# A change to a kernel

A Trainium2 kernel in raw Bass. Each change is traced through the code before it is run; then its result is given, and at the end why.

## The inputs

From the reference program:

~~~python
D_MODEL = 1024
BATCH = 1
SEQ = 512
DEPTH = 2
DEC_BATCH = 8
DEC_SEQ = 8
PAST_LEN = 2048
PAGE_SIZE = 128
N_MIXERS = 2
N_MLA_LAYERS = (DEPTH + N_MIXERS - 1) // N_MIXERS
N_SSM_LAYERS = DEPTH // N_MIXERS
N_HEADS = 16
D_NOPE = 64
D_ROPE = 32
D_V = 64
Q_LORA = 512
KV_LORA = 256
ROPE_THETA = 10000.0
Q_BLOCK = 128
D_IN_MLA = Q_LORA + KV_LORA + D_ROPE
GROUP_SIZE = 16
N_GROUPS = D_MODEL // GROUP_SIZE
STATE_DIM = 64
DT_MIN = 1e-3
DT_MAX = 1e-1
D_FF = 4 * D_MODEL
EPS = 1e-6
kernel_name = "hybrid_mla_s5_decoder_step"
~~~

The reference program's inputs, by name, type and shape:

~~~text
x_prompt: float32 [1, 512, 1024]
x_sample: float32 [8, 8, 1024]
cache_ckv: float32 [1, 160, 128, 256]
cache_kpe: float32 [1, 160, 128, 32]
state_ssm_re: float32 [1, 8, 64, 64]
state_ssm_im: float32 [1, 8, 64, 64]
page_table: int32 [8, 16]
norm_mix: float32 [2, 1024]
norm_mlp: float32 [2, 1024]
norm_final: float32 [1024]
mla_w_in: float32 [1, 1024, 800]
mla_q_norm: float32 [1, 512]
mla_kv_norm: float32 [1, 256]
mla_w_q_up: float32 [1, 512, 1536]
mla_w_kv_up: float32 [1, 256, 2048]
mla_w_o: float32 [1, 1024, 1024]
ssm_a_re: float32 [1, 64, 64]
ssm_a_im: float32 [1, 64, 64]
ssm_log_dt: float32 [1, 64]
ssm_b_re: float32 [1, 64, 64, 16]
ssm_b_im: float32 [1, 64, 64, 16]
ssm_c_re: float32 [1, 64, 16, 64]
ssm_c_im: float32 [1, 64, 16, 64]
ssm_d: float32 [1, 1024]
ssm_w_glu: float32 [1, 1024, 2048]
mlp_w1: float32 [2, 1024, 4096]
mlp_w2: float32 [2, 4096, 1024]
~~~

## The kernel

This version passes the check below. Parts that the changes do not touch are left out, as marked.

~~~python
from contextlib import ExitStack
import math
import concourse.bass as bass
# ... lines 4 to 9 stand in the diff
ds = bass.ds
P = 128
D = 1024
KT = D // P
SEQ, DEC_B, DEC_Q = 512, 8, 8
NS = DEC_B * DEC_Q
N = SEQ + NS
HALF = N // 2
HEADS, NOPE, ROPE, DV = 16, 64, 32, 64
QL_D, KV_D = 512, 256
# ... lines 20 to 22 left out
BLK = SEQ // P
PAGES, PAGE = 16, 128
PAST = PAGES * PAGE
FF = 4 * D
EPS = 1e-6
NEG = -1e30
GROUPS, GS, ST = 64, 16, 64
GP = GROUPS // 2
T = 8
# ... lines 32 to 38 stand in the diff
class Tally:
    def __init__(self, sem):
        self.sem, self.n, self.i, self.stride, self.k = sem, 0, None, 0, 0
    def add(self, k=1):
# ... lines 43 to 56 left out
def build(nc, I, O):
    ctx = ExitStack()
    with ctx:
        def sb(name, shape, dt=F32):
# ... lines 61 to 71 stand in the diff
        ropeq = sb("ropeq", [P, N])
        ropek = sb("ropek", [P, N])
        cmask = sb("cmask", [P, P])
        nmask = sb("nmask", [P, DEC_Q])
        vecs = sb("vecs", [P, VROWS])
        sq = sb("sq", [P, 2, N])
# ... lines 78 to 80 left out
        tmpa = sb("tmpa", [P, 2, N])
# ... lines 82 to 84 left out
        offset = [0]
# ... lines 86 to 106 left out
        offset[0] = mark
        SW = PAST + DEC_Q
        S = view(2 * SW).rearrange("p (a n) -> p a n", a=2)
        PT = view(PAST).rearrange("p (g n) -> p g n", g=PAGES)
        PTN = view(P)
        cT = view(2 * 2 * 256).rearrange("p (a r n) -> p a r n", a=2, r=2)
        kpT = view(2 * 256).rearrange("p (a n) -> p a n", a=2)
# ... lines 114 to 125 stand in the diff
        PW = view(20 * GP).rearrange("p (a q) -> p a q", a=20)
# ... lines 127 to 133 left out
        offset[0] = 0
# ... lines 135 to 138 left out
        offset[0] = 0
        view = in_arena
        U = view(GROUPS * NC).rearrange("p (g c) -> p g c", g=GROUPS)
# ... lines 142 to 148 stand in the diff
        bank23 = ctx.enter_context(nc.psum_tensor("bank23", [P, 2, 512], F32))
        bank45 = ctx.enter_context(nc.psum_tensor("bank45", [P, 2, 512], F32))
        bank6 = ctx.enter_context(nc.psum_tensor("bank6", [P, 512], F32))
        bank7 = ctx.enter_context(nc.psum_tensor("bank7", [P, 512], F32))
        pair = [bank01, bank23]
# ... lines 154 to 160 left out
        x_in = sem("x_in")
# ... lines 162 to 169 stand in the diff
        sq_used = sem("sq_used")
# ... lines 171 to 173 left out
        h_ready = sem("h_ready")
        z_ready = sem("z_ready")
# ... lines 176 to 194 left out
        dt_done, dt_sb, ov_done, ol_sb, olt_done, olt_sb = (
            sem("dt_done"), sem("dt_sb"), sem("ov_done"), sem("ol_sb"), sem("olt_done"), sem("olt_sb"))
        wkvf_in, os_done, os_sb = sem("wkvf_in"), sem("os_done"), sem("os_sb")
# ... lines 198 to 201 left out
        hd_out, u_in, mi_zero, mi_in, bst_in, cs_in, h0_in = (
            sem("hd_out"), sem("u_in"), sem("mi_zero"), sem("mi_in"), sem("bst_in"), sem("cs_in"),
# ... lines 204 to 206 left out
        yc_done, yc_sb, yb_done, yb_sb, g_sb = (sem("yc_done"), sem("yc_sb"), sem("yb_done"),
                                                sem("yb_sb"), sem("g_sb"))
# ... lines 209 to 237 stand in the diff
        w_o = I["mla_w_o"][0].rearrange("(k p) n -> p k n", p=P)
        w_glu = I["ssm_w_glu"][0].rearrange("(k p) n -> p k n", p=P)
        w_up = [I["mlp_w1"][i].rearrange("(k p) n -> p k n", p=P) for i in range(2)]
        w_down = [I["mlp_w2"][i].rearrange("(k p) n -> p k n", p=P) for i in range(2)]
        def col(w, k0, m):
            return w[:, k0:k0 + 8, m * P:(m + 1) * P] if isinstance(m, int) else w[:, k0:k0 + 8, ds(m * P, P)]
        def apart(eng):
            eng.sem_inc(waited, 1)
# ... lines 246 to 253 stand in the diff
            sp.dma_start(cmask[:, :], I["c_cmask"]).then_inc(const_in, 16)
# ... lines 255 to 263 left out
            sp.dma_start(ptab[:, :], I["page_table"].rearrange("a b -> (a b)").rearrange("(o n) -> o n", o=1))\
# ... lines 265 to 276 stand in the diff
            sp.dma_start(nat[0:GP, 2, 0:2], I["ssm_log_dt"][0].rearrange("(q a) -> q a", a=2)).then_inc(s5_in, 16)
            for a, part in enumerate(("re", "im")):
                sp.dma_start(Bn[:, a, :, :], I[f"ssm_b_{part}"][0].rearrange("g p i -> (g p) i")
# ... lines 280 to 285 stand in the diff
                for h in range(2):
                    sp.dma_start(wq[:, :, h, 0:HD], w_qup[:, :, ds(p * (2 * HD) + h * HD, HD)]).then_inc(hw_in, 16)
                for r in range(2):
                    for c in range(2):
                        sp.dma_start(wkv[:, r, c, :, :],
                                     w_kvup[:, r, ds(p * (2 * P), 2 * P)].rearrange("p (h c n) -> p c h n", h=2, c=2)
                                     [:, c]).then_inc(hw_in, 16)
            with sp.Fori(0, PAIRS) as p:
# ... lines 294 to 299 stand in the diff
                    for g in range(PAGES):
                        r = sp.value_load(ptab[0:1, ds(i * (2 * PAGES) + (par * PAGES + g), 1)],
                                          min_val=0, max_val=I["cache_ckv"].shape[1] - 1)
                        sp.dma_start(pages[:, par, g, :], I["cache_ckv"][0][ds(r, 1)].rearrange("o p n -> (o p) n"))\
# ... lines 304 to 336 stand in the diff
                sp.dma_start(h0n[:, 2 * a:2 * a + 2, :],
# ... lines 338 to 340 left out
            for r in range(T):
                sp.dma_start(U[GS * r:GS * r + GS, :, :],
# ... lines 343 to 357 stand in the diff
                apart(pool)
                pool.dma_start(BSTD[:, :, ds(c * QC, QC), :], bstc[:, :, :, :]).then_inc(prep_out, 16)
                pool.wait_ge(ca_ready, c + 1 + CREDIT)
                apart(pool)
# ... lines 362 to 365 left out
                apart(pool)
                pool.dma_start(KD.rearrange("g i n -> i g n")[:, ds(c * (2 * QC), 2 * QC), :],
# ... lines 368 to 373 stand in the diff
                .then_inc(out_sem, 16)
# ... lines 375 to 388 left out
            with pool.Fori(0, DEC_B // 2) as i:
                for par in range(2):
                    pool.wait_ge(sc_done, i * 18 + CREDIT)
                    apart(pool)
# ... lines 393 to 400 stand in the diff
                pool.dma_start(MI[GS * r:GS * r + GS, :, GS * s:P],
                               KD.rearrange("g i n -> i g n")[:, :, 0:P - GS * s]).then_inc(mi_in, 16)
            for k in range(KT):
                pool.wait_ge(h_ready, H_MIX1 + k + 1)
                pool.dma_start(HDR[k * P:(k + 1) * P].rearrange("p s c -> p (s c)"), hT[:, k, :]).then_inc(hd_out, 16)
            pool.wait_ge(f_sb, 2)
            for a, part in enumerate(("re", "im")):
                pool.dma_start(O[f"sample_ssm_{part}"][0].rearrange("b g p -> (b g p)")
                               .rearrange("(t m n) -> m t n", m=P, n=P),
# ... lines 410 to 415 stand in the diff
                rows = P if j < BLK else NS
                pool.dma_start(dst, arena[0:rows, (j % 2) * D:(j % 2) * D + D]).then_inc(y_out[j % 2], 16)
# ... lines 418 to 421 left out
        def _(pe):
# ... lines 423 to 450 left out
            with pe.Fori(0, GP // QC) as c:
# ... lines 452 to 460 left out
                for half in range(2):
                    for q in range(QC):
                        for a in range(2):
                            rows = slice(64 * half, 64 * half + 64)
# ... lines 465 to 468 left out
            def sum_squares(n, q_end):
                pe.wait_ge(sq_used, q_end)
                for a in range(2):
# ... lines 472 to 492 stand in the diff
            pe.wait_ge(h_ready, H_CKV + 2)
# ... lines 494 to 639 left out
            pe.wait_ge(olt_sb, DEC_B + CREDIT)
            pe.wait_ge(wkvf_in, 16)
            for h in range(HEADS):
                for r in range(2):
                    ins = pe.matmul(bank01[64 * (h % 2):64 * (h % 2) + 64, 0, (h // 2) * NS:(h // 2 + 1) * NS],
                                    wkvf[:, r, h * P + NOPE:(h + 1) * P],
# ... lines 646 to 690 stand in the diff
            for a in range(2):
# ... lines 692 to 740 left out
            for k in range(KT):
# ... lines 742 to 761 stand in the diff
                rows = P if j < BLK else NS
                for k in range(KT):
                    if j == 0:
                        pe.wait_ge(h_ready, H_FIN + k + 1)
                    ins = transpose(pair[j % 2][0:rows, k // 4, (k % 4) * P:(k % 4 + 1) * P],
                                    hT[:, k, j * P:j * P + rows])
                ins.then_inc(tile_done, 1)
        @block.scalar
        def _(act):
# ... lines 771 to 806 left out
            with act.Fori(0, GP // QC) as c:
                act.wait_ge(yt_done, c + 1)
                act.wait_ge(prep_left, c + CREDIT)
                copy(bstc.rearrange("p a q n -> p a (q n)"), bank01[:, :, :]).then_inc(yt_sb, 1)
# ... lines 811 to 821 stand in the diff
                copy(halves(cqT[:, m, :] if m < 4 else ckvT[:, m - 4, :]), src).then_inc(tile_free, 1)
            root(1)
            root(2)
            for j in range(BLK):
                act.wait_ge(nat_done, j + 1)
                copy(ckvNat[:, j // 2, j % 2, :], pair[j % 2][:, 0, 0:KV_D])
                copy(kpeNat[:, j, :], pair[j % 2][:, 0, KV_D:KV_D + ROPE]).then_inc(nat_sb, 1)
# ... lines 829 to 871 left out
            with act.Fori(0, DEC_B // 2) as i:
# ... lines 873 to 884 left out
                for par in range(2):
                    act.wait_ge(ov_done, i * 2 + par + CREDIT)
                    for j in range(5):
                        act.wait_ge(dt_done, i * 10 + (par * 5 + j + 1) + CREDIT)
                        bank = [bank6, bank7][j % 2]
                        if j < 4:
                            copy(PT[:, 4 * j:4 * j + 4, :].rearrange("p g n -> p (g n)"), bank[:, :]).then_inc(dt_sb, 1)
                        else:
# ... lines 893 to 919 stand in the diff
                act.wait_ge(xs_done, j + 1)
                src = bank01[:, j % 2, 0:n * 2 * NC].rearrange("p (q a c) -> p q a c", q=n, a=2)
                copy(Z[:, 1:PC, :, 3 * j:3 * j + n].rearrange("p c a q -> p q a c"), src[:, :, :, 0:PC - 1])
                copy(XF[:, :, :, 3 * j:3 * j + n].rearrange("p c a q -> p q a c"), src[:, :, :, PC - 1:NC])\
                    .then_inc(xs_sb, 1)
            def chunk_outputs(k):
                act.wait_ge(yc_done, k + 1)
# ... lines 927 to 934 left out
            copy(tmpa[:, 1, 0:512], bank7[:, :]).then_inc(f_sb, 1)
            copy(sq[0:GP, 0, 0:2 * P], bank6[0:GP, 0:2 * P]).then_inc(f_sb, 1)
            for k in range(KT):
                if k + 1 < KT:
# ... lines 939 to 947 stand in the diff
                    .then_inc(sig_ready, 1)
                act.wait_ge(x_new, m + 1)
# ... lines 950 to 961 stand in the diff
                    .then_inc(tile_free, 1)
        @block.vector
        def _(dve):
            for s in (ql_sb, olt_sb, ca_ready, z_ready):
                dve.sem_inc(s, CREDIT)
# ... lines 967 to 973 left out
            def clear_acc():
                own(dve.memset(acc[:, :], 0.0))
                settle()
            def add_square(n, place):
                dve.wait_ge(sq_ready, n + 1)
                dve.wait_ge(sq_used, n)
                tt(acc[:, :], acc[:, :], sq[:, place, :], ALU.add).then_inc(sq_used, 1)
            def norm(n, width, tiles, src, dst, v, by_token=False):
# ... lines 982 to 986 left out
                for k in range(tiles):
                    out, x, r = dst[:, k, :], src[:, k, :], rstd[:, :]
                    if by_token:
                        out = out.rearrange("p (s c) -> p s c", s=T)
                        x = x.rearrange("p (c s) -> p s c", s=T)
# ... lines 992 to 997 stand in the diff
# ... lines 998 to 1101 left out
                step.leave(GP // QC)
# ... lines 1103 to 1117 stand in the diff
                .then_inc(tile_free, 1)
            settle()
            dve.wait_ge(tile_free, T_B)
# ... lines 1121 to 1170 left out
            with dve.Fori(0, DEC_B // 2) as i:
# ... lines 1172 to 1184 left out
                for par in range(2):
# ... lines 1186 to 1188 left out
                    dve.wait_ge(ov_done, i * 2 + (par + 1) + CREDIT)
# ... lines 1190 to 1192 left out
                    dve.wait_ge(olt_done, i * 2 + (par + 1) + CREDIT)
# ... lines 1194 to 1216 stand in the diff
            dve.tensor_copy(Z[:, PC:NC, :, :].rearrange("p b a q -> p a b q"),
                            bank6[:, :].rearrange("p (a b q) -> p a b q", a=2, b=DEC_B)).then_inc(h0_sb, 1)
# ... lines 1219 to 1253 left out
            for k in range(KT):
                dve.wait_ge(yb_done, k + 1)
                dve.scalar_tensor_tensor(out=halves(hT[:, k, :]), in0=halves(hT[:, k, :]),
                                         scalar=vecs[:, V_D + k:V_D + k + 1], in1=bank45[:, :, 0:HALF],
                                         op0=ALU.mult, op1=ALU.add).then_inc(yb_sb, 1)
# ... lines 1259 to 1264 stand in the diff
                x = xT[:, m, :].rearrange("p (c s) -> p s c", s=T)
# ... lines 1266 to 1273 stand in the diff
        "mla_w_kv_up", "mla_w_o", "ssm_a_re", "ssm_a_im", "ssm_log_dt", "ssm_b_re", "ssm_b_im", "ssm_c_re",
        "ssm_c_im", "ssm_d", "ssm_w_glu", "mlp_w1", "mlp_w2"]
_OUTS = [("y_prompt", (1, SEQ, D)), ("y_sample", (DEC_B, DEC_Q, D)),
# ... lines 1277 to 1282 left out
    half = ROPE // 2
# ... lines 1284 to 1301 left out
    arrays, ins, outs = {}, {}, {}
# ... lines 1303 to 1305 left out
        ins[name] = nc.dram_tensor(f"in_{name}", a.shape, mybir.dt.from_np(a.dtype), kind="ExternalInput").ap()
    for name, shape in _OUTS:
# ... lines 1308 to 1311 left out
~~~

## The check

Each version is built for the chip and then run in the instruction-level simulator with its race detector on. The run must end, and the outputs must be finite and agree with the reference within bounds. A version can fail by a data race, a semaphore race, a deadlock, NaN or inf, wrong values, a read of memory that it has not written, or a refusal by the build. The simulator fills memory that was never written with NaN and refuses most reads of bytes that still belong to an earlier tile.

## Change 1, to the kernel above

~~~diff
--- before.py
+++ after.py
@@ -4,6 +4,7 @@
 from concourse import mybir
 from concourse.alu_op_type import AluOpType as ALU
 F32 = mybir.dt.float32
+F32R = mybir.dt.float32r
 I32 = mybir.dt.int32
 ACT = mybir.ActivationFunctionType
 AX = mybir.AxisListType
@@ -32,7 +33,10 @@
 NC = N // T
 PC = SEQ // T
 QC = 4
-SLOTS = 8
+RAW = 4
+CUT = 2
+HI, LO = 0, 1
+PASSES = ((HI, (HI, LO)), (LO, (HI,)))
 V_MIX, V_MLP, V_FIN, V_Q, V_KV, V_D = 0, 16, 32, 40, 44, 46
 VROWS = 54
 CREDIT = 1
@@ -61,11 +65,16 @@
             return ctx.enter_context(nc.sbuf_tensor(name, shape, dt))
         def sem(name):
             return ctx.enter_context(nc.semaphore(name))
+        def sb_with_parts(name, shape, parts_shape, parts_dt):
+            base = (nc.sbuf_base + 31) // 32 * 32
+            whole = sb(name, shape)
+            return whole, nc.alloc_sbuf_tensor_at(name + "_parts", parts_shape, parts_dt, offset=base)
+        arena, zR = sb_with_parts("arena", [P, 18432], [P, FF // P // 2, 2, N], F32R)
+        side, hR = sb_with_parts("side", [P, 2 * KT * N], [P, KT, 2, N], F32R)
         xT = sb("xT", [P, KT, N])
         hT = sb("hT", [P, KT, N])
-        wring = sb("wring", [P, SLOTS, 8, P])
-        arena = sb("arena", [P, 18432])
-        side = sb("side", [P, 8192])
+        wraw = sb("wraw", [P, RAW, 8, P])
+        wR = sb("wR", [P, CUT, 2, 8, P], F32R)
         yblk = sb("yblk", [P, 2, T, P])
         ident = sb("ident", [P, P])
         ones = sb("ones", [P, P])
@@ -114,12 +123,12 @@
         QLb = view(2 * 256).rearrange("p (a r n) -> p a r n", a=2, r=2)
         QPb = view(2 * P).rearrange("p (a n) -> p a n", a=2)
         OLn = view(256)
-        pages = side[:, :].rearrange("p (a g n) -> p a g n", a=2, g=PAGES)
+        pages = side[:, 0:8192].rearrange("p (a g n) -> p a g n", a=2, g=PAGES)
         kpeN = sq[:, 0, 0:NS]
         kpeNat = sq[:, 1, 0:(BLK + 1) * ROPE].rearrange("p (t n) -> p t n", n=ROPE)
         ckvNat = tmpa[:, :, 0:512].rearrange("p a (t n) -> p a t n", t=2)
-        wkvf = wring[:, 0:4, :, :].rearrange("p a k n -> p (a k n)").rearrange("p (r n) -> p r n", r=2)
-        zT = arena[:, :].rearrange("p (m n) -> p m n", m=FF // P)
+        wkvf = wraw[:, 0:4, :, :].rearrange("p a k n -> p (a k n)").rearrange("p (r n) -> p r n", r=2)
+        hid = sq
         offset[0] = 0
         xnat = view((BLK + 1) * D).rearrange("p (t n) -> p t n", n=D)
         nat = view(30 * P).rearrange("p (a n) -> p a n", a=30)
@@ -142,7 +151,7 @@
         Z = view(NC * 2 * GP).rearrange("p (c a q) -> p c a q", a=2, q=GP)
         XF = view((DEC_B + 1) * 2 * GP).rearrange("p (c a q) -> p c a q", a=2, q=GP)
         BC = view(2 * GP * P).rearrange("p (a q n) -> p a q n", a=2, q=GP)
-        MI = side[:, :].rearrange("p (g n) -> p g n", g=GROUPS)
+        MI = side[:, 0:8192].rearrange("p (g n) -> p g n", g=GROUPS)
         h0n = yblk[:, 0, 0:4, :]
         XG = tmpa[:, 0, :].rearrange("p (a c q) -> p a c q", a=2, q=GP)
         bank01 = ctx.enter_context(nc.psum_tensor("bank01", [P, 2, 512], F32))
@@ -162,8 +171,12 @@
         s5_in = sem("s5_in")
         vec_done = sem("vec_done")
         vec_sb = sem("vec_sb")
-        w_loaded = [sem(f"w_loaded{s}") for s in range(SLOTS)]
-        w_used = [sem(f"w_used{s}") for s in range(SLOTS)]
+        w_loaded = [sem(f"w_loaded{s}") for s in range(RAW)]
+        w_hi = sem("w_hi")
+        w_lo = sem("w_lo")
+        blk_done = sem("blk_done")
+        h_hi, h_lo = sem("h_hi"), sem("h_lo")
+        z_hi, z_lo = sem("z_hi"), sem("z_lo")
         tile_done = sem("tile_done")
         tile_free = sem("tile_free")
         sq_ready = sem("sq_ready")
@@ -209,29 +222,34 @@
         f_ready, f_done, f_sb = sem("f_ready"), sem("f_done"), sem("f_sb")
         out_sem, aprep = sem("out_sem"), sem("aprep")
         y_out = [sem("y_out0"), sem("y_out1")]
-        base_a = [0] * 8
-        base_b = [1] * 7 + [0]
-        base = [b + 1 for b in base_b]
-        stages = {}
-        for name, blocks in (("up0", 32), ("down0", 32), ("glu", 16), ("up1", 32), ("down1", 32)):
-            stages[name] = list(base)
-            base = [b + blocks // 8 for b in base]
+        B_A = 0
+        B_B = B_A + 7
+        B_MLP = [B_B + 8, B_B + 8 + 64 + 16]
+        B_GLU = B_MLP[0] + 64
+        B_END = B_MLP[1] + 64
         T_X, T_A = 0, 8
         T_B = T_A + 7
-        T_UP0 = T_B + 8
-        T_DN0 = T_UP0 + 32
-        T_GLU = T_DN0 + 8
-        T_UP1 = T_GLU + 16
-        T_DN1 = T_UP1 + 32
-        T_OUT = T_DN1 + 8
+        T_MLP = [T_B + 8, T_B + 8 + 48 + 16]
+        T_GLU = T_MLP[0] + 48
+        T_OUT = T_MLP[1] + 48
+        R_A, R_B, R_MLP, R_GLU, R_END = 0, 8, [16, 32], 24, 40
         Q_MIX0, Q_CQ, Q_CKV, Q_MLP0, Q_MIX1, Q_MLP1, Q_FIN, Q_END = 0, 8, 12, 14, 22, 30, 38, 46
         H_MIX0, H_CQ, H_CKV, H_MLP0, H_MIX1, H_MLP1, H_FIN = 0, 8, 12, 14, 22, 30, 38
+        def loads(n, raw):
+            extra = 32 if raw == 6 % RAW else 0
+            if isinstance(n, int):
+                return 16 * (n // RAW + 1) + (extra if n >= 6 else 0)
+            return n * (16 // RAW) + (16 - (16 // RAW) * raw + extra)
         def halves(t):
             return t.rearrange("p (a n) -> p a n", a=2)
         def row(t, m):
             if isinstance(m, int):
                 return t[:, m, :]
             return t[:, ds(m, 1), :].rearrange("p o n -> p (o n)")
+        def part_of(t, m, which):
+            if isinstance(m, int):
+                return t[:, m, which, :]
+            return t[:, ds(m, 1), which, :].rearrange("p o n -> p (o n)")
         w_in = I["mla_w_in"][0].rearrange("(k p) n -> p k n", p=P)
         w_qup = I["mla_w_q_up"][0].rearrange("(k p) n -> p k n", p=P)
         w_kvup = I["mla_w_kv_up"][0].rearrange("(r p) n -> p r n", p=P)
@@ -246,8 +264,11 @@
         block = ctx.enter_context(nc.Block())
         @block.sync
         def _(sp):
-            def load_block(slot, src):
-                sp.dma_start(wring[:, slot, :, :], src).then_inc(w_loaded[slot], 16)
+            def load_block(n, src, slot=None):
+                slot = n % RAW if slot is None else slot
+                sp.wait_ge(w_hi, n - RAW + 1)
+                sp.wait_ge(w_lo, n - RAW + 1)
+                sp.dma_start(wraw[:, slot, :, :], src).then_inc(w_loaded[slot], 16)
             sp.dma_start(ident[:, :], I["c_ident"]).then_inc(const_in, 16)
             sp.dma_start(ropeq[64:128, :], I["c_ropeq"]).then_inc(const_in, 16)
             sp.dma_start(ropek[64:128, :], I["c_ropek"]).then_inc(const_in, 16)
@@ -265,12 +286,8 @@
                 .then_inc(tab_in, 16)
             sp.dma_start(xnat[:, 0:BLK, :], I["x_prompt"][0].rearrange("(t p) n -> p t n", p=P)).then_inc(x_in, 16)
             sp.dma_start(xnat[0:NS, BLK, :], I["x_sample"].rearrange("b q n -> (b q) n")).then_inc(x_in, 16)
-            for m in range(6):
-                load_block(m, col(w_in, 0, m))
-            c0 = QL_D + KV_D
-            sp.dma_start(wring[:, 6, :, 64:96], w_in[:, :, c0:c0 + 32]).then_inc(w_loaded[6], 16)
-            sp.dma_start(wring[:, 6, :, 96:112], w_in[:, :, c0 + 16:c0 + 32]).then_inc(w_loaded[6], 16)
-            sp.dma_start(wring[:, 6, :, 112:128], w_in[:, :, c0:c0 + 16]).then_inc(w_loaded[6], 16)
+            for m in range(4):
+                sp.dma_start(wraw[:, m, :, :], col(w_in, 0, m)).then_inc(w_loaded[m], 16)
             flat = lambda a: a[0].rearrange("g p -> (g p)").rearrange("(q n) -> q n", n=P)
             sp.dma_start(nat[0:GP, 0, :], flat(I["ssm_a_re"])).then_inc(s5_in, 16)
             sp.dma_start(nat[0:GP, 1, :], flat(I["ssm_a_im"])).then_inc(s5_in, 16)
@@ -280,6 +297,14 @@
                              .rearrange("(q n) i -> n q i", n=P)).then_inc(s5_in, 16)
                 sp.dma_start(Cn[:, a, :, :], I[f"ssm_c_{part}"][0].rearrange("g o p -> (g o) p")
                              .rearrange("(t m) p -> m t p", m=P)).then_inc(s5_in, 16)
+            for m in (4, 5):
+                load_block(m, col(w_in, 0, m))
+            sp.wait_ge(w_hi, 3)
+            sp.wait_ge(w_lo, 3)
+            c0 = QL_D + KV_D
+            sp.dma_start(wraw[:, 2, :, 64:96], w_in[:, :, c0:c0 + 32]).then_inc(w_loaded[2], 16)
+            sp.dma_start(wraw[:, 2, :, 96:112], w_in[:, :, c0 + 16:c0 + 32]).then_inc(w_loaded[2], 16)
+            sp.dma_start(wraw[:, 2, :, 112:128], w_in[:, :, c0:c0 + 16]).then_inc(w_loaded[2], 16)
             sp.wait_ge(prep_left, GP // QC + CREDIT)
             sp.wait_ge(tile_free, T_X + 8)
             def pair_weights(p):
@@ -294,6 +319,7 @@
                 sp.wait_ge(uk_done, p + CREDIT)
                 pair_weights(p)
             sp.wait_ge(tab_in, 16)
+            sp.wait_ge(blk_done, B_B)
             with sp.Fori(0, DEC_B // 2) as i:
                 for par in range(2):
                     sp.wait_ge(ov_done, i * 2 + CREDIT)
@@ -304,33 +330,31 @@
                             .then_inc(page_in[par], 16)
                         sp.dma_start(KP[:, par, g, :], I["cache_kpe"][0][ds(r, 1)].rearrange("o p n -> (o p) n"))\
                             .then_inc(page_in[par], 16)
-            sp.wait_ge(tile_done, T_A + 4)
+            sp.wait_ge(w_hi, B_B)
+            sp.wait_ge(w_lo, B_B)
             sp.dma_start(wkvf[:, :, :], w_kvup).then_inc(wkvf_in, 16)
-            sp.wait_ge(tile_done, T_B)
-            for s in range(4, 8):
-                load_block(s, col(w_o, 0, s))
             sp.wait_ge(os_done, 1)
+            for m in range(RAW):
+                sp.dma_start(wraw[:, (B_B + m) % RAW, :, :], col(w_o, 0, m)).then_inc(w_loaded[(B_B + m) % RAW], 16)
+            for m in range(RAW, 8):
+                load_block(B_B + m, col(w_o, 0, m))
+            def load_mlp(i):
+                for half in range(2):
+                    n0 = B_MLP[i] + 32 * half
+                    with sp.Fori(0, 4) as it:
+                        for s in range(4):
+                            load_block(it * 4 + (n0 + s), w_up[i][:, :, ds(it * (4 * P) + (16 * half + s) * P, P)],
+                                       (n0 + s) % RAW)
+                    n0 += 16
+                    with sp.Fori(0, 4) as it:
+                        for s in range(4):
+                            k0 = 16 * half + 8 * (s % 2)
+                            load_block(it * 4 + (n0 + s), w_down[i][:, k0:k0 + 8, ds(it * (2 * P) + (s // 2) * P, P)],
+                                       (n0 + s) % RAW)
+            load_mlp(0)
             for s in range(4):
-                load_block(s, col(w_o, 0, s))
-            def load_up(i, tile0):
-                with sp.Fori(0, 4) as it:
-                    for s in range(8):
-                        sp.wait_ge(tile_done, it * 8 + (tile0 - 8 + s + 1))
-                        load_block(s, col(w_up[i], 0, it * 8 + s))
-            def load_down(i, tile0):
-                for s in range(8):
-                    sp.wait_ge(tile_done, tile0 - 8 + s + 1)
-                    load_block(s, col(w_down[i], 8 * (s % 4), s // 4))
-                with sp.Fori(1, 4) as it:
-                    for s in range(8):
-                        if s % 4 == 3:
-                            sp.wait_ge(tile_done, it * 2 + (tile0 - 2 + s // 4 + 1))
-                        else:
-                            sp.wait_ge(w_used[s], it + 4 * i)
-                        load_block(s, col(w_down[i], 8 * (s % 4), it * 2 + s // 4))
-            load_up(0, T_UP0)
-            load_down(0, T_DN0)
-            sp.wait_ge(tile_done, T_GLU)
+                load_block(B_GLU + s, w_glu[:, :, (s // 2) * P + (s % 2) * D:(s // 2 + 1) * P + (s % 2) * D])
+            sp.wait_ge(blk_done, B_GLU)
             sp.wait_ge(prep_left, GP // QC + CREDIT)
             sp.dma_start(BC[:, :, :, :], BSTD[:, :, :, :]).then_inc(bst_in, 16)
             for a, part in enumerate(("re", "im")):
@@ -343,15 +367,15 @@
                              HDR[:, T - 1 - r, :].rearrange("(g i) c -> i g c", i=GS)).then_inc(u_in, 16)
             sp.wait_ge(xs_done, 11)
             sp.dma_start(BC[:, :, :, :], CSD[:, :, :, :]).then_inc(cs_in, 16)
-            for it in range(2):
-                for s in range(8):
-                    sp.wait_ge(tile_done, T_GLU + s + 1 if it else T_GLU - 1 + s // 4)
-                    load_block(s, w_glu[:, :, (it * 4 + s // 2) * P + (s % 2) * D:(it * 4 + s // 2 + 1) * P + (s % 2) * D])
-            load_up(1, T_UP1)
-            load_down(1, T_DN1)
+            with sp.Fori(1, 4) as it:
+                for s in range(4):
+                    load_block(it * 4 + (B_GLU + s), w_glu[:, :, ds(it * (2 * P) + (s // 2) * P + (s % 2) * D, P)],
+                               (B_GLU + s) % RAW)
+            load_mlp(1)
         @block.gpsimd
         def _(pool):
             pool.sem_inc(prep_left, CREDIT)
+            pool.sem_inc(z_lo, CREDIT)
             pool.memset(ones[:, :], 1.0).then_inc(ones_set, 1)
             with pool.Fori(0, GP // QC) as c:
                 pool.wait_ge(yt_sb, c + 1 + CREDIT)
@@ -368,6 +392,12 @@
                                kdc[0:GS].rearrange("p q a n -> p (q a) n")).then_inc(prep_out, 16)
                 pool.wait_ge(prep_out, c * 64 + 64)
                 pool.sem_inc(prep_left, 1)
+            def rest_of(n0, mask=None):
+                for k in range(KT):
+                    pool.wait_ge(h_hi, n0 + k + 1)
+                    pool.tensor_tensor(hR[:, k, LO, :], hT[:, k, :], hR[:, k, HI, :].bitcast(F32), ALU.subtract)\
+                        .then_inc(h_lo, 1)
+            rest_of(R_A)
             pool.wait_ge(nat_sb, 5)
             pool.dma_start(O["sample_kpe"].rearrange("a b q n -> (a b q) n"), kpeNat[0:NS, BLK, :]).then_inc(out_sem, 16)
             pool.dma_start(O["prompt_kpe"][0, 0].rearrange("(t p) n -> p t n", p=P), kpeNat[:, 0:BLK, :])\
@@ -393,8 +423,21 @@
                     pool.tensor_copy(QLb[:, par, :, :], QL[:, :, ds(i * (2 * P) + par * P, P)]).then_inc(qb_ready, 1)
                     pool.tensor_copy(QPb[0:ROPE, par, :], QPE[0:ROPE, ds(i * (2 * P) + par * P, P)])\
                         .then_inc(qb_ready, 1)
-            pool.wait_ge(ov_done, DEC_B + CREDIT)
-            pool.memset(side[:, :], 0.0).then_inc(mi_zero, 1)
+            rest_of(R_B)
+            def rest_of_hidden(i):
+                for half in range(2):
+                    z0 = 32 * i + 16 * half
+                    with pool.Fori(0, 8) as it:
+                        for s in range(2):
+                            pool.wait_ge(z_hi, it * 2 + (z0 + s + 1))
+                            apart(pool)
+                            m = it * 2 + s
+                            pool.tensor_tensor(part_of(zR, m, LO), hid[:, s, :], part_of(zR, m, HI).bitcast(F32),
+                                               ALU.subtract).then_inc(z_lo, 1)
+            rest_of(R_MLP[0])
+            rest_of_hidden(0)
+            pool.wait_ge(blk_done, B_MLP[0] + 48)
+            pool.memset(MI[:, :, :], 0.0).then_inc(mi_zero, 1)
             pool.wait_ge(mi_zero, 1)
             for r in range(T):
                 s = T - 1 - r
@@ -410,6 +453,9 @@
                                tmpa[:, 1, a * 256:a * 256 + 256].rearrange("p (t n) -> p t n", t=2)).then_inc(out_sem, 16)
                 pool.dma_start(O[f"prompt_ssm_{part}"][0, 0].rearrange("g p -> (g p)").rearrange("(q n) -> q n", n=P),
                                sq[0:GP, 0, a * P:a * P + P]).then_inc(out_sem, 16)
+            rest_of(R_GLU)
+            rest_of(R_MLP[1])
+            rest_of_hidden(1)
             for j in range(BLK + 1):
                 pool.wait_ge(tile_free, T_OUT + j + 1)
                 dst = O["y_prompt"][0, j * P:(j + 1) * P, :] if j < BLK else O["y_sample"].rearrange("b q n -> (b q) n")
@@ -472,21 +518,29 @@
                     ins = pe.matmul(bank45[:, a, 0:HALF], ones[:, :], acc[:, a * HALF:(a + 1) * HALF],
                                     start=True, stop=True)
                 ins.then_inc(ss_done, 1)
+            def block_mm(n, bank, tokens, first, last, s=None, m=slice(0, P)):
+                s = n % CUT if s is None else s
+                pe.wait_ge(w_hi, n + 1)
+                pe.wait_ge(w_lo, n + 1)
+                for k in range(8):
+                    for wp, parts in PASSES:
+                        for xp in parts:
+                            for a in range(2):
+                                ins = pe.matmul(bank[:, a, 0:HALF], wR[:, s, wp, k, :],
+                                                tokens(k, xp)[:, a * HALF:(a + 1) * HALF],
+                                                start=(first and k == 0 and (wp, xp) == (HI, HI)),
+                                                stop=(last and k == 7 and wp == LO))
+                ins.then_inc(blk_done, 1)
+            from_h = lambda k, xp: hR[:, k, xp, :]
             sum_squares(0, Q_CQ)
             for m in range(7):
-                if m == 6:
+                if m == 5:
                     sum_squares(1, Q_CKV)
                 pe.wait_ge(tile_free, T_A + m - 1)
-                bank = pair[(T_A + m) % 2]
-                rows = slice(0, P) if m < 6 else slice(64, P)
-                pe.wait_ge(w_loaded[m], 16 if m < 6 else 48)
-                for k in range(KT):
-                    if m == 0:
-                        pe.wait_ge(h_ready, H_MIX0 + k + 1)
-                    for a in range(2):
-                        ins = pe.matmul(bank[rows, a, 0:HALF], wring[:, m, k, rows], hT[:, k, a * HALF:(a + 1) * HALF],
-                                        start=(k == 0), stop=(k == KT - 1))
-                ins.then_inc(tile_done, 1)
+                if m == 0:
+                    pe.wait_ge(h_hi, R_A + 8)
+                    pe.wait_ge(h_lo, R_A + 8)
+                block_mm(B_A + m, pair[(T_A + m) % 2], from_h, True, True)
             pe.wait_ge(var_ready, 2)
             sum_squares(2, Q_MLP0)
             pe.wait_ge(tile_free, T_B)
@@ -646,45 +700,32 @@
                                     OLT[:, r, :, :].rearrange("p b (q h) -> p b q h", h=HEADS)[:, :, :, h],
                                     start=(r == 0), stop=(r == 1))
             ins.then_inc(os_done, 1)
-            pe.wait_ge(os_sb, 1)
+            pe.wait_ge(h_hi, R_B + 8)
+            pe.wait_ge(h_lo, R_B + 8)
             for m in range(8):
                 pe.wait_ge(tile_free, T_B + m - 1)
-                pe.wait_ge(w_loaded[m], 16 * base_b[m] + 16 + (32 if m == 6 else 0))
-                for k in range(KT):
-                    for a in range(2):
-                        ins = pe.matmul(pair[(T_B + m) % 2][:, a, 0:HALF], wring[:, m, k, :],
-                                        hT[:, k, a * HALF:(a + 1) * HALF], start=(k == 0), stop=(k == KT - 1))
-                ins.then_inc(tile_done, 1)
-            def loaded(s, before):
-                pe.wait_ge(w_loaded[s], before * 16 + (16 + (32 if s == 6 else 0)))
-            def up(i, tile0, b, h0):
-                pe.wait_ge(h_ready, h0 + 8)
-                with pe.Fori(0, 4) as it:
-                    for s in range(8):
-                        pe.wait_ge(tile_free, it * 8 + (tile0 + s - 1))
-                        loaded(s, it + b[s])
-                        for k in range(KT):
-                            for a in range(2):
-                                ins = pe.matmul(pair[(tile0 + s) % 2][:, a, 0:HALF], wring[:, s, k, :],
-                                                hT[:, k, a * HALF:(a + 1) * HALF], start=(k == 0), stop=(k == KT - 1))
-                        ins.then_inc(tile_done, 1)
-            def down(i, tile0, b, z0):
-                with pe.Fori(0, 4) as it:
-                    for j in range(2):
-                        pe.wait_ge(tile_free, it * 2 + (tile0 + j - 1))
-                        for c in range(4):
-                            s = 4 * j + c
-                            loaded(s, it + b[s])
-                            pe.wait_ge(z_ready, z0 + 8 * c + 8 + CREDIT)
-                            for k in range(8):
-                                for a in range(2):
-                                    ins = pe.matmul(pair[(tile0 + j) % 2][:, a, 0:HALF], wring[:, s, k, :],
-                                                    zT[:, 8 * c + k, a * HALF:(a + 1) * HALF],
-                                                    start=(c == 0 and k == 0), stop=(c == 3 and k == 7))
-                            ins.then_inc(w_used[s], 1) if c < 3 else ins.then_inc(tile_done, 1)
+                block_mm(B_B + m, pair[(T_B + m) % 2], from_h, True, True)
+            def mlp(i):
+                pe.wait_ge(h_hi, R_MLP[i] + 8)
+                pe.wait_ge(h_lo, R_MLP[i] + 8)
+                for half in range(2):
+                    n0, t0, z0 = B_MLP[i] + 32 * half, T_MLP[i] + 24 * half, 32 * i + 16 * half
+                    with pe.Fori(0, 4) as it:
+                        for s in range(4):
+                            pe.wait_ge(tile_free, it * 4 + (t0 + s - 1))
+                            block_mm(it * 4 + (n0 + s), pair[(t0 + s) % 2], from_h, True, True, (n0 + s) % CUT)
+                    pe.wait_ge(z_lo, z0 + 16 + CREDIT)
+                    pe.wait_ge(z_hi, z0 + 16)
+                    n0, t0 = n0 + 16, t0 + 16
+                    with pe.Fori(0, 4) as it:
+                        for s in range(4):
+                            if s % 2 == 0:
+                                pe.wait_ge(tile_free, it * 2 + (t0 + s // 2 - 1))
+                            block_mm(it * 4 + (n0 + s), pair[(t0 + s // 2) % 2],
+                                     lambda k, xp, c=s % 2: zR[:, 8 * c + k, xp, :],
+                                     s % 2 == 0, s % 2 == 1, (n0 + s) % CUT)
             sum_squares(3, Q_MIX1)
-            up(0, T_UP0, stages["up0"], H_MLP0)
-            down(0, T_DN0, stages["down0"], 0)
+            mlp(0)
             sum_squares(4, Q_MLP1)
             pe.wait_ge(h0_in, 32)
             pe.wait_ge(tile_free, T_GLU)
@@ -742,20 +783,14 @@
                 if k + 1 < KT:
                     chunk_outputs(k + 1)
                 outputs_by_channel(k)
-            b = stages["glu"]
-            pe.wait_ge(g_sb, KT)
-            with pe.Fori(0, 2) as it:
-                for s in range(8):
-                    pe.wait_ge(tile_free, it * 8 + (T_GLU + s - 1))
-                    loaded(s, it + b[s])
-                    for k in range(KT):
-                        for a in range(2):
-                            ins = pe.matmul(pair[(T_GLU + s) % 2][:, a, 0:HALF], wring[:, s, k, :],
-                                            hT[:, k, a * HALF:(a + 1) * HALF], start=(k == 0), stop=(k == KT - 1))
-                    ins.then_inc(tile_done, 1)
+            pe.wait_ge(h_hi, R_GLU + 8)
+            pe.wait_ge(h_lo, R_GLU + 8)
+            with pe.Fori(0, 4) as it:
+                for s in range(4):
+                    pe.wait_ge(tile_free, it * 4 + (T_GLU + s - 1))
+                    block_mm(it * 4 + (B_GLU + s), pair[(T_GLU + s) % 2], from_h, True, True, (B_GLU + s) % CUT)
             sum_squares(5, Q_FIN)
-            up(1, T_UP1, stages["up1"], H_MLP1)
-            down(1, T_DN1, stages["down1"], 32)
+            mlp(1)
             sum_squares(6, Q_END)
             for j in range(BLK + 1):
                 pe.wait_ge(tile_free, T_OUT + j - 1)
@@ -811,11 +846,26 @@
                 act.wait_ge(kd_done, c + 1 + CREDIT)
                 copy(kdc[0:GS, :, 0, :], bank23[0:GS, 0, :].rearrange("p (q n) -> p q n", q=QC))
                 copy(kdc[0:GS, :, 1, :], bank23[0:GS, 1, :].rearrange("p (q n) -> p q n", q=QC)).then_inc(kd_sb, 1)
+            def cut_block(n, raw=None, place=None):
+                raw = n % RAW if raw is None else raw
+                place = n % CUT if place is None else place
+                q = n // RAW if isinstance(n, int) else None
+                act.wait_ge(w_loaded[raw], loads(n, raw))
+                if not (isinstance(n, int) and n < CUT):
+                    act.wait_ge(blk_done, n - CUT + 1)
+                act.activation(wR[:, place, HI, :, :], wraw[:, raw, :, :], ACT.Copy).then_inc(w_hi, 1)
+            def cut_tokens(n0, ready, r0):
+                for k in range(KT):
+                    act.wait_ge(ready, r0 + k + 1 if r0 is not None else 1)
+                    act.activation(hR[:, k, HI, :], hT[:, k, :], ACT.Copy).then_inc(h_hi, 1)
             root(0)
             act.wait_ge(prep_left, GP // QC + CREDIT)
+            cut_tokens(R_A, h_ready, H_MIX0)
+            cut_block(0)
             for m in range(6):
                 n = Q_CQ + m
-                act.wait_ge(tile_done, T_A + m + 1)
+                cut_block(m + 1)
+                act.wait_ge(blk_done, B_A + m + 1)
                 act.wait_ge(sq_used, n - 1)
                 src = pair[(T_A + m) % 2][:, :, 0:HALF]
                 act.activation(halves(sq[:, n % 2, :]), src, ACT.Square).then_inc(sq_ready, 1)
@@ -893,27 +943,48 @@
                             copy(PTN[0:DEC_Q, :], bank[0:DEC_Q, 0:P]).then_inc(dt_sb, 1)
             act.wait_ge(os_done, 1)
             copy(hT[:, :, SEQ:N], bank01[:, 0, :].rearrange("p (k n) -> p k n", k=KT)).then_inc(os_sb, 1)
-            def squares(tile0, q0, count, signal=None, signal0=0):
-                done, d0 = (tile_free, tile0) if signal is None else (signal, signal0)
-                with act.Fori(0, count // 2) as it:
-                    for j in range(2):
-                        act.wait_ge(done, it * 2 + (d0 + j + 1))
-                        act.wait_ge(sq_used, it * 2 + (q0 + j - 1))
-                        act.activation(sq[:, j, :], row(xT, it * 2 + j), ACT.Square).then_inc(sq_ready, 1)
-            def relus(tile0, z0):
-                with act.Fori(0, 4) as it:
-                    for s in range(8):
-                        act.wait_ge(tile_done, it * 8 + (tile0 + s + 1))
-                        if z0 or s >= 2:
-                            act.wait_ge(z_ready, it * 8 + (z0 + s - 1) + CREDIT)
-                        else:
-                            act.wait_ge(z_ready, it * 8 + CREDIT)
-                        act.activation(halves(tmpa[:, s % 2, :]), pair[(tile0 + s) % 2][:, :, 0:HALF], ACT.Relu)\
-                            .then_inc(tile_free, 1)
-            squares(T_B, Q_MLP0, 8)
+            def mlp(i):
+                for half in range(2):
+                    n0, t0, z0 = B_MLP[i] + 32 * half, T_MLP[i] + 24 * half, 32 * i + 16 * half
+                    act.wait_ge(tile_free, t0)
+                    with act.Fori(0, 4) as it:
+                        for s in range(4):
+                            n = it * 4 + (n0 + s)
+                            cut_block(n + 1, (n0 + s + 1) % RAW, (n0 + s + 1) % CUT)
+                            act.wait_ge(blk_done, n + 1)
+                            act.wait_ge(z_ready, it * 4 + max(z0 + s - 1, 0) + CREDIT)
+                            act.activation(halves(tmpa[:, s % 2, :]), pair[(t0 + s) % 2][:, :, 0:HALF], ACT.Relu)\
+                                .then_inc(tile_free, 1)
+                            act.wait_ge(z_ready, it * 4 + (z0 + s + 1 + CREDIT))
+                            act.activation(part_of(zR, it * 4 + s, HI), hid[:, s % 2, :], ACT.Copy).then_inc(z_hi, 1)
+                    n0, t0 = n0 + 16, t0 + 16
+                    q0 = (Q_MIX1, Q_FIN)[i]
+                    def down(it):
+                        for j in range(2):
+                            for c in range(2):
+                                n = it * 4 + (n0 + 2 * j + c)
+                                if isinstance(n, int) and n + 1 == B_END:
+                                    continue
+                                cut_block(n + 1, (n0 + 2 * j + c + 1) % RAW, (n0 + 2 * j + c + 1) % CUT)
+                            if half == 1:
+                                act.wait_ge(tile_free, it * 2 + (t0 + j + 1))
+                                act.wait_ge(sq_used, it * 2 + (q0 + j - 1))
+                                act.activation(sq[:, j, :], row(xT, it * 2 + j), ACT.Square).then_inc(sq_ready, 1)
+                    final = (i, half) == (1, 1)
+                    with act.Fori(0, 4 - final) as it:
+                        down(it)
+                    if final:
+                        down(3)
+            cut_tokens(R_B, os_sb, None)
+            cut_block(B_B)
+            for m in range(KT):
+                cut_block(B_B + m + 1)
+                act.wait_ge(tile_free, T_B + m + 1)
+                act.wait_ge(sq_used, Q_MLP0 + m - 1)
+                act.activation(sq[:, m % 2, :], xT[:, m, :], ACT.Square).then_inc(sq_ready, 1)
             root(3)
-            relus(T_UP0, 0)
-            squares(T_DN0, Q_MIX1, 8)
+            cut_tokens(R_MLP[0], h_ready, H_MLP0)
+            mlp(0)
             root(4)
             for j in range(11):
                 n = min(3, GP - 3 * j)
@@ -939,9 +1010,13 @@
                     chunk_outputs(k + 1)
                 act.wait_ge(yb_sb, k + 1)
                 act.activation(hT[:, k, :], hT[:, k, :], ACT.Gelu_apprx_tanh).then_inc(g_sb, 1)
+            act.wait_ge(yc_done, KT)
+            cut_tokens(R_GLU, g_sb, 0)
             act.wait_ge(out_sem, 16 * 9)
             for m in range(KT):
-                act.wait_ge(tile_done, T_GLU + 2 * m + 2)
+                cut_block(B_GLU + 2 * m + 1)
+                cut_block(B_GLU + 2 * m + 2)
+                act.wait_ge(blk_done, B_GLU + 2 * m + 2)
                 if m >= 2:
                     act.wait_ge(x_new, m - 1)
                 act.activation(halves(tmpa[:, m % 2, :]), pair[(T_GLU + 1) % 2][:, :, 0:HALF], ACT.Sigmoid)\
@@ -950,12 +1025,12 @@
                 act.wait_ge(sq_used, Q_MLP1 + m - 1)
                 act.activation(sq[:, m % 2, :], xT[:, m, :], ACT.Square).then_inc(sq_ready, 1)
             root(5)
-            relus(T_UP1, 32)
-            squares(T_DN1, Q_FIN, 8)
+            cut_tokens(R_MLP[1], h_ready, H_MLP1)
+            mlp(1)
             root(6)
             for j in range(BLK + 1):
                 rows = P if j < BLK else NS
-                act.wait_ge(tile_done, T_OUT + j + 1)
+                act.wait_ge(tile_done, 8 + j + 1)
                 if j >= 2:
                     act.wait_ge(y_out[j % 2], 16 * (j // 2))
                 copy(arena[0:rows, (j % 2) * D:(j % 2 + 1) * D].rearrange("p (a n) -> p a n", a=2), pair[j % 2][0:rows, :, :])\
@@ -992,6 +1067,12 @@
                         r = r.rearrange("p (c s) -> p s c", s=T)
                     dve.scalar_tensor_tensor(out=out, in0=x, scalar=vecs[:, v + k:v + k + 1], in1=r,
                                              op0=ALU.mult, op1=ALU.mult).then_inc(h_ready, 1)
+            def cut_rest(n, raw=None, place=None):
+                raw = n % RAW if raw is None else raw
+                place = n % CUT if place is None else place
+                dve.wait_ge(w_hi, n + 1)
+                tt(wR[:, place, LO, :, :], wraw[:, raw, :, :], wR[:, place, HI, :, :].bitcast(F32), ALU.subtract)\
+                    .then_inc(w_lo, 1)
             clear_acc()
             for k in range(KT):
                 add_square(k, k % 2)
@@ -1103,15 +1184,18 @@
             norm(0, D, KT, xT, hT, V_MIX)
             own(dve.memset(acc[:, :], 0.0))
             settle()
+            cut_rest(0)
             for m in range(4):
+                cut_rest(m + 1)
                 add_square(Q_CQ + m, m % 2)
             dve.wait_ge(ss_done, 2)
             own(dve.memset(acc[:, :], 0.0))
             settle()
             for m in range(2):
+                cut_rest(5 + m)
                 add_square(Q_CKV + m, m % 2)
             norm(1, QL_D, 4, cqT, cqT, V_Q)
-            dve.wait_ge(tile_done, T_B)
+            dve.wait_ge(blk_done, B_B)
             bank = pair[(T_A + 6) % 2]
             own(tt(halves(tmpa[64:96, 0, :]), bank[64:96, :, 0:HALF], halves(ropek[64:96, :]), ALU.mult))
             tt(halves(tmpa[64:96, 1, :]), bank[96:128, :, 0:HALF], halves(ropek[96:128, :]), ALU.mult)\
@@ -1194,23 +1278,48 @@
                     dve.tensor_copy(OLT[:, :, ds(i * 2 + par, 1), :].rearrange("p r o n -> p r (o n)"),
                                     bank23[:, 1, 0:256].rearrange("p (r n) -> p r n", r=2)).then_inc(olt_sb, 1)
                 step.leave(DEC_B // 2)
-            def residual(tile0, q0):
-                clear_acc()
-                with dve.Fori(0, 4) as it:
-                    for j in range(2):
-                        dve.wait_ge(tile_done, it * 2 + (tile0 + j + 1))
-                        x = row(xT, it * 2 + j)
-                        tt(halves(x), halves(x), pair[(tile0 + j) % 2][:, :, 0:HALF], ALU.add).then_inc(tile_free, 1)
-                        add_square(it * 2 + (q0 + j), j)
-            def hidden(tile0, z0):
-                with dve.Fori(0, 4) as it:
-                    for s in range(8):
-                        dve.wait_ge(tile_free, it * 8 + (tile0 + s + 1))
-                        tt(row(zT, it * 8 + s), tmpa[:, s % 2, :], tmpa[:, s % 2, :], ALU.mult).then_inc(z_ready, 1)
-            residual(T_B, Q_MLP0)
+            def residual(m, j):
+                x = row(xT, m)
+                tt(halves(x), halves(x), pair[j][:, :, 0:HALF], ALU.add).then_inc(tile_free, 1)
+            def mlp(i):
+                for half in range(2):
+                    n0, t0, z0 = B_MLP[i] + 32 * half, T_MLP[i] + 24 * half, 32 * i + 16 * half
+                    with dve.Fori(0, 4) as it:
+                        for s in range(4):
+                            n = it * 4 + (n0 + s)
+                            cut_rest(n + 1, (n0 + s + 1) % RAW, (n0 + s + 1) % CUT)
+                            dve.wait_ge(tile_free, it * 4 + (t0 + s + 1))
+                            dve.wait_ge(z_lo, it * 4 + max(z0 + s - 1, 0) + CREDIT)
+                            tt(hid[:, s % 2, :], tmpa[:, s % 2, :], tmpa[:, s % 2, :], ALU.mult).then_inc(z_ready, 1)
+                    n0, t0 = n0 + 16, t0 + 16
+                    q0 = (Q_MIX1, Q_FIN)[i]
+                    if half == 1:
+                        clear_acc()
+                    def down(it):
+                        for j in range(2):
+                            for c in range(2):
+                                n = it * 4 + (n0 + 2 * j + c)
+                                if isinstance(n, int) and n + 1 == B_END:
+                                    continue
+                                cut_rest(n + 1, (n0 + 2 * j + c + 1) % RAW, (n0 + 2 * j + c + 1) % CUT)
+                            dve.wait_ge(blk_done, it * 4 + (n0 + 2 * j + 2))
+                            residual(it * 2 + j, (t0 + j) % 2)
+                            if half == 1:
+                                add_square(it * 2 + (q0 + j), j)
+                    final = (i, half) == (1, 1)
+                    with dve.Fori(0, 4 - final) as it:
+                        down(it)
+                    if final:
+                        down(3)
+            clear_acc()
+            cut_rest(B_B)
+            for m in range(KT):
+                cut_rest(B_B + m + 1)
+                dve.wait_ge(blk_done, B_B + m + 1)
+                residual(m, (T_B + m) % 2)
+                add_square(Q_MLP0 + m, m % 2)
             norm(3, D, KT, xT, hT, V_MLP)
-            hidden(T_UP0, 0)
-            residual(T_DN0, Q_MIX1)
+            mlp(0)
             norm(4, D, KT, xT, hT, V_MIX + 8, by_token=True)
             own(dve.memset(Z[:, 0, :, :], 0.0))
             dve.wait_ge(h0_done, 1)
@@ -1259,6 +1368,8 @@
             clear_acc()
             for m in range(KT):
                 g = tmpa[:, m % 2, :]
+                cut_rest(B_GLU + 2 * m + 1)
+                cut_rest(B_GLU + 2 * m + 2)
                 dve.wait_ge(sig_ready, m + 1)
                 tt(halves(g), halves(g), pair[T_GLU % 2][:, :, 0:HALF], ALU.mult).then_inc(tile_free, 2)
                 dve.wait_ge(tile_free, T_GLU + 2 * m + 2)
@@ -1266,8 +1377,7 @@
                 tt(x, x, g.rearrange("p (s c) -> p s c", s=T), ALU.add).then_inc(x_new, 1)
                 add_square(Q_MLP1 + m, m % 2)
             norm(5, D, KT, xT, hT, V_MLP + 8)
-            hidden(T_UP1, 32)
-            residual(T_DN1, Q_FIN)
+            mlp(1)
             norm(6, D, KT, xT, hT, V_FIN)
 _INS = ["x_prompt", "x_sample", "cache_ckv", "cache_kpe", "state_ssm_re", "state_ssm_im", "page_table",
         "norm_mix", "norm_mlp", "norm_final", "mla_w_in", "mla_q_norm", "mla_kv_norm", "mla_w_q_up",
~~~

### Trace

1. Hunks in order:
   - F32R, RAW=4, CUT=2, PASSES.
   - `zR` aliases `arena`; `hR` aliases `side`, which grows to 9216 words. `wraw` and `wR` replace `wring`.
   - `pages` and `MI` are cut to 8192 words; `wkvf` moves to `wraw`; `hid = sq`.
   - Semaphores `w_hi`, `w_lo`, `blk_done`, `h_hi`, `h_lo`, `z_hi`, `z_lo`.
   - B_, T_ and R_ constants, `loads`, `part_of`.
   - SP load order; Pool `rest_of` and `rest_of_hidden`; the MI memset wait.
   - PE `block_mm` and `mlp`; ACT cuts and relus; DVE `cut_rest`, `mlp`, `residual`; final `tile_done` at 8+j+1.

2. Constants. B_B=7, B_MLP=[15,95], B_GLU=79, B_END=159. T_B=15, T_MLP=[23,87], T_GLU=71, T_OUT=135. One MLP is 2×(16+16)=64 blocks and 2×(16+8)=48 tiles, so 15+64=79, 79+16=95, 23+48=71 and 71+16=87. T_GLU stays odd, so the gate is in `pair[0]` and the value in `pair[1]`, as ACT and DVE read them.

3. Aliases. `zR` is 16·2·576=18432 words, equal to `arena`. `hR` is 8·2·576=9216, equal to `side`. `wkvf` takes 4·8·128=4096 words, all of `wraw`. Weight storage is 16 KiB + 16 KiB against the old 32 KiB, so growth is 4 KiB from `side`. Several allocations are left out, so the total cannot be formed; some risk remains.

4. Does `loads` match the DMAs? Slot 2: block 2 gives 16 and block 6 gives 3×16, so 64; `loads(6)`=32+32=64. Block 10 expects 48+32=80, one more load. Slot 3: block 3 gives 16, block 7 gives 32, as expected. Symbolic n=4q+raw: 4n+16-4·raw=16(q+1), plus 32 in slot 2. The counts agree.

5. Raw slot reuse. `load_block(4)` waits for both cuts at 1, so block 0 has been read by ACT and DVE. Block 6 waits for 3, freeing slot 2. Its columns 0:64 keep block 2's weights: written, finite, and only rows 64:128 of the result are used. `wkvf` waits for both cuts at 7. Blocks 7 to 10 follow `os_done`, the last read of `wkvf`; block 11 waits for 8.

6. `wR` reuse. ACT waits `blk_done, n - CUT + 1`, so cutting block 2 waits for block 0. DVE writes LO after `w_hi, n + 1`, hence after the same wait. HI is overwritten only after PE finished that block, which needed `w_lo`, so DVE's read is over too.

7. Startup deadlock? ACT cuts tokens, then block 0, then m+1 before tile m. DVE cuts 0 before its first loop and 1 to 4 in it, then waits `ss_done, 2`. PE issues `sum_squares(1)` at m=5, after block 4, whose LO exists. It needs `sq_used` 12, from tiles 0 to 3. Only then does block 5 need `w_lo` 6, which DVE gives after `ss_done`. At m=6 this would have been a cycle; at m=5 it closes. SP blocks on cuts before its `prep_left` wait, but the printed preparation inputs are already issued.

8. `side` users. Pages start after `blk_done` 7, the last A read of `hR`. `cut_tokens(R_B)` follows `os_done` on ACT, after attention. The MI memset waits `blk_done` 63, which is 15+32+16, the last up block of half 1; `rest_of_hidden(0)` precedes it on Pool. `cut_tokens(R_GLU)` waits `yc_done, KT`, after the MI chunk outputs. The MI matmul lines themselves are left out.

9. O projection. ACT cuts 8 to 15 while PE runs 7 to 14; cutting 15 waits for `blk_done` 14. SP's `load_mlp(0)` supplies it, waiting for cuts of 12. DVE follows with `cut_rest` before `residual`. PE block m waits `tile_free` 15+m-1, so its bank pair was emptied two tiles before.

10. MLP up, half 0. At idx 0 ACT waits `z_ready` 1, relus, then waits for 2 and copies `hid[0]` to HI; Pool raises `z_lo`. DVE idx 2 waits `z_lo` 1+CREDIT=2, so Pool has finished idx 0, and Pool followed `z_hi`, so ACT's read is done too. At it=1, s=0 the max gives 4+CREDIT, one stricter than needed; ACT already waited for idx 3's product, and Pool needs only the old HI. No cycle. Last trip: idx 15 raises `z_hi` to 16 and `z_lo` to 17, exactly what PE awaits.

11. MLP down. Tile m takes blocks c=0 and 1; start is only on c=0, k=0, HI·HI, stop on the last LO pass. Each `a` is its own bank, and within a bank no other group opens. SP rows 16·half+8·(s%2) match `zR[:, 8 * c + k]`. DVE waits both blocks, then adds. In half 1 `Square` overwrites `sq`, i.e. `hid`; it follows `tile_free` of a down tile, after PE's `z_lo` wait, so Pool's reads are over.

12. Half boundary: the next half's first block is cut in the last down trip. ACT waits `tile_free` 47=23+24. New `zR` writes follow PE's last down block through that count.

13. GLU. Block 79 is cut at the end of `mlp(0)`. ACT m=0 cuts 80 (`blk_done` 79) and 81 (80), then waits 81. PE's block 81 needs `tile_free` 72, from DVE's +2 after the m=0 sigmoid. At m=1 ACT's cut of 83 waits for block 81, which is reachable. m=7 cuts 94 and 95; SP's loads run ahead, `load_block(82)` needing cuts of 79.

14. The end. `down(3)` with ints: n=143+12+3=158, n+1=159=B_END, skipped on ACT and DVE alike. Only the eight X transposes and the output transposes are seen to raise `tile_done`, so 8+j+1 fits; other uses would be in left-out lines.

15. Operands. Stationary and moving are both F32R, 288 columns, fp32 PSUM output. Pool's `tensor_tensor` touches only SBUF. Precision: HI·HI+HI·LO+LO·HI drops only LO·LO, which is tiny. The Trainium skill does not say how F32R writes round, but the subtraction follows whatever HI holds.

16. hT overwrites: `norm(3)` and `norm(5)` follow blocks that needed `h_lo`, so Pool's reads of `hT` are finished.

17. Weighing: no fault found. The riskiest new access is DVE's write of `hid` while ACT and Pool read it, closed by `dve.wait_ge(z_lo, it * 4 + max(z0 + s - 1, 0) + CREDIT)`. What remains is space and builder handling of the aliased F32R tensors. The forecast is a pass.

Verdict before the run: it passes the check (chance of passing: 77 in 100).

### Result

The version passed the check.

## Why change 1 passed

A near version failed with a semaphore race:

~~~text
SemaphoreRace: Activation (I-6797) increments semaphore 119:tile_free from 47 to 48 and is not ordered after PE (I-4007)'s wait for it >= 47, which can be met by DVE (I-8389) (incremented it to 47) and also by this update: on hardware the wait may pass after either.
~~~

From that version to this one:

~~~diff
--- before.py
+++ after.py
@@ -947,4 +947,5 @@
                 for half in range(2):
                     n0, t0, z0 = B_MLP[i] + 32 * half, T_MLP[i] + 24 * half, 32 * i + 16 * half
+                    act.wait_ge(tile_free, t0)
                     with act.Fori(0, 4) as it:
                         for s in range(4):
~~~

`tile_free` has two incrementers: ACT raises it after each relu, DVE after each `residual`. The change most easily breaks where a down stage hands over to the next up stage. In `mlp(0)`, half 1, `t0` = 23+24 = 47. PE's second up block waits `pe.wait_ge(tile_free, it * 4 + (t0 + s - 1))` = 47. That count should mean that DVE has emptied tile 46, because tiles 46 and 48 share `pair[0]`.

ACT's relu of tile 47 otherwise needs only `blk_done` and an earlier `z_ready`. DVE runs the next block's `cut_rest` before its last `residual`, so PE can finish tile 47 while that add is pending. ACT's increment could then stand in for DVE's.

The near version lacks only `act.wait_ge(tile_free, t0)`. Its message names these parties: PE's wait for 47, DVE's increment to 47, and an unordered ACT increment to 48. With the line, ACT increments only after 47 is reached. The wait cannot cycle, because ACT has already cut the last down block and the next up block.

The rule is the message's: a wait must not be satisfiable by a second increment that is ordered neither after the wait nor after the increments that the wait counts. The fault is in the count: here the matmuls of tile 48 would still be held back from `pair[0]`, because `block_mm` also waits for `w_lo` 49, which DVE raises in `cut_rest` after that last `residual`.

On a chip. No chip run of this version is shown, and a pass in the simulator leaves that open.

The trace in hindsight. Step 12 comes nearest. It finds "ACT waits `tile_free` 47=23+24" but credits the line with ordering `zR` writes. ACT's later `blk_done` wait orders those already, since PE runs the up block after the down blocks. The line's real work, keeping ACT's increment behind DVE's, is not stated in any step. Step 17 names `hid` as the riskiest access instead.



Steps 3, 8 and 14 leaned on left-out lines: the space total, the MI matmuls, and other uses of `tile_done`. The pass settles space, the builder's handling of the aliased F32R tensors, and the `tile_done` count in the simulator.

To carry over. When two engines increment one counting semaphore in alternating stages, check at each handover that the second engine's first increment is ordered after the first engine's last one or after the wait that counts that one; otherwise a PSUM reuse wait can be met by the wrong engine.
